# A change to a kernel

A Trainium2 kernel in raw Bass. Each change is traced through the code before it is run; then its result is given, and at the end why.

## The inputs

From the reference program:

~~~python
D_MODEL = 1024
BATCH = 1
SEQ = 256
DEPTH = 2
GRID_W = 64
Q_BLOCK = 128
HEAD_DIM = 64
ROPE_THETA = 10000.0
EPS = 1e-6
NEG_INF = -1e30
A_HEADS = 8
A_KV_HEADS = 2
B_HEADS = 8
B_BRANCHES = ((128, 1), (512, 4), (2048, 16))
NUM_BUCKETS = 32
REL_MAX_DISTANCE = 1024
C_HEADS = 16
C_Q_RANK = 256
C_KV_RANK = 128
C_NOPE_DIM = 64
C_ROPE_DIM = 32
C_V_DIM = 64
D_FF = 4 * D_MODEL
A_Q_W = A_HEADS * HEAD_DIM
A_KV_W = A_KV_HEADS * HEAD_DIM
B_W = B_HEADS * HEAD_DIM
AB_IN_W = A_Q_W + 2 * A_KV_W + 3 * B_W
AB_OUT_IN = A_Q_W + B_W
C_DOWN_W = C_Q_RANK + C_KV_RANK + C_ROPE_DIM
C_QK_DIM = C_NOPE_DIM + C_ROPE_DIM
C_OUT_IN = C_HEADS * C_V_DIM
N_EVEN = (DEPTH + 1) // 2
N_ODD = DEPTH // 2
N_MIXERS = 4
RMS_EPS = 1e-6
D_FF_2 = ((8 * D_MODEL // 3 + 255) // 256) * 256
DA_HEAD_DIM = 64
DA_HEADS = D_MODEL // (2 * DA_HEAD_DIM)
DA_QBLOCK = 128
RT_HEADS = 4
RT_KEY_DIM = D_MODEL // RT_HEADS
RT_VAL_DIM = 2 * RT_KEY_DIM
RT_CHUNK = 128
SG_WIDTH = 3 * D_MODEL
SG_GROUPS = 8
def setup_inputs(seed=0):
    out = dict(first_inputs(seed))
    for name, value in second_inputs(seed + 1).items():
        if name != "x":
            out[name + "_2"] = value
    return out
def setup_inputs(seed=0):
    import zlib
    import numpy as np
    out = dict(_drawn_inputs(seed))
    spreads = {}
    factors = {'norm_mix_g': 4.603,
     'a_q_norm_g': 8.0,
     'a_k_norm_g': 8.0,
     'c_q_norm_g': 8.0,
     'c_kv_norm_g': 4.633,
     'ffn1_norm_2': 3.913,
     'ffn2_norm_2': 5.488,
     'da_q_gain_2': 7.313,
     'da_k_gain_2': 7.709,
     'da_subln_2': 10.739,
     'rt_subln_2': 58.045}
    for name, (base, spread) in spreads.items():
        noise = np.random.default_rng([zlib.crc32(name.encode()), seed]).standard_normal(out[name].shape)
        drawn = base * np.exp(spread * noise) if base else spread * noise
        out[name] = __import__('jax').numpy.asarray(drawn.astype(out[name].dtype))
    for name, factor in factors.items():
        out[name] = (out[name] * factor).astype(out[name].dtype)
    return out
~~~

## The kernel

This version passes the check below. Parts that the changes do not touch are left out, as marked.

~~~python
from contextlib import ExitStack
import math
import numpy as np
import concourse.bass as bass
from concourse import mybir
F32 = mybir.dt.float32
F32R = mybir.dt.float32r
BF16 = mybir.dt.bfloat16
ALU = mybir.AluOpType
ACT = mybir.ActivationFunctionType
AX_X = mybir.AxisListType.X
P = 128
T = 256
TB = T // P
D = 1024
KC = D // P
SLAB = 2048
IN_W = SLAB // KC
OUT_K = SLAB // D
RAW = 6
SPLIT = 3
EPS = 1e-6
WARM = 9
FINAL_Q = 4
HD = 64
A_HEADS, B_HEADS, C_HEADS, DA_HEADS, RT_HEADS = 8, 8, 16, 8, 4
C_NOPE, C_ROPE, C_RANK = 64, 32, 256
C_QK = C_NOPE + C_ROPE
# ... lines 29 to 44 left out
FIRST = {}
# ... lines 46 to 80 left out
C_ID, C_ONES, C_BLK, C_ROTA, C_ROTC, C_FLIP = (k * P for k in range(6))
C_HOT = 6 * P
C_CNT = C_HOT + REL
# ... lines 84 to 89 stand in the diff
    return static if i is None else i * step + static
def program(nc, weights, x, gains, columns, consts, rel_bias, lam, rope_gain, scratch, out):
    with ExitStack() as ctx:
        def sb(name, shape, dt=F32):
            return ctx.enter_context(nc.sbuf_tensor(name, shape, dt))
# ... lines 95 to 97 left out
        whi = sb("whi", [P, SPLIT, SLAB], F32R)
        wlo = sb("wlo", [P, SPLIT, SLAB], F32R)
        h = sb("h", [P, TB, D])
        xn = sb("xn", [P, TB * D])
        xhl = sb("xhl", [P, KC, 2, T], F32R)
        xh, xl = xhl[:, :, 0, :], xhl[:, :, 1, :]
        hid = sb("hid", [P, 3, 2 * T])
        hidh = sb("hidh", [P, 3, 2, T], F32R)
# ... lines 106 to 112 stand in the diff
        first_cols, ident = first_in[:, 0:KC], first_in[:, KC:KC + P]
        zero = sb("zero", [P, 512], BF16)
# ... lines 115 to 122 left out
        rstd8 = sb("rstd8", [P, 2, 8])
# ... lines 124 to 128 left out
        rstd = sb("rstd", [P, TB])
        mx = sb("mx", [P, 4, TB])
        nmx = sb("nmx", [P, 4, TB])
        den = sb("den", [P, 4, TB])
# ... lines 133 to 139 stand in the diff
        up = [ups[:, k, :] for k in range(4)]
        accs = ctx.enter_context(nc.psum_tensor("accs", [P, 4, 512], F32))
# ... lines 142 to 144 left out
        slab_used = sem("slab_used")
# ... lines 146 to 148 left out
        tabs_loaded = sem("tabs_loaded")
# ... lines 150 to 164 left out
        def S(name):
            if name not in SEMS:
                SEMS[name] = sem(name)
            return SEMS[name]
        def W(part, n, k, lo, hi, width=IN_W):
            return part[:, n % SPLIT, k * width + lo:k * width + hi]
        def first_high(act, part):
            half = slice(part * SLAB // 2, (part + 1) * SLAB // 2)
# ... lines 173 to 176 left out
            nc.scalar.copy(whi[:, 0, half], raw[:, 0, half]).then_inc(S("first_half") if part == 0 else hi_ready, 1)
        def first_low(dve, part):
            half = slice(part * SLAB // 2, (part + 1) * SLAB // 2)
# ... lines 180 to 185 left out
        def split_high(act, m, i=None):
            act.wait_ge(raw_loaded[m % RAW], after(16 * (m // RAW + 1), i, 16))
            if m >= SPLIT:
                act.wait_ge(slab_used, after(m - SPLIT + 1, i, RAW))
            nc.scalar.copy(whi[:, m % SPLIT, :], raw[:, m % RAW, :]).then_inc(hi_ready, 1)
        def split_low(dve, m, i=None):
            dve.wait_ge(hi_ready, after(m + 1, i, RAW))
            nc.vector.tensor_tensor(wlo[:, m % SPLIT, :], raw[:, m % RAW, :],
                                    whi[:, m % SPLIT, :].bitcast(F32),
                                    ALU.subtract).then_inc(lo_ready, 1)
        def three(out_ap, sh, sl, mh, ml, first, last):
            nc.tensor.matmul(out_ap, sh, mh, start=first, stop=False)
            nc.tensor.matmul(out_ap, sh, ml, start=False, stop=False)
            return nc.tensor.matmul(out_ap, sl, mh, start=False, stop=last)
        def project_features(n, bank, blocks=(0, 1)):
# ... lines 201 to 216 left out
        def project_wide(n, banks, blocks=(0, 1)):
            for j in blocks:
                bank = banks[j]
# ... lines 220 to 227 left out
        def project_tokens(n, bank, lo=0, hi=IN_W, blocks=range(TB)):
# ... lines 229 to 235 left out
        def project_out(n, fh, fl, first=False, last=False, blocks=range(TB), halves=range(2),
                        rows=range(OUT_K)):
# ... lines 238 to 270 left out
        def first_tokens(pe, n, q, bank):
            def part(t, first, low):
                for k in range(first, first + 4):
                    dst = bank[:, t * T:(t + 1) * T]
# ... lines 275 to 436 left out
        def bring_table(function):
            slot = int(function == ACT.Exp)
            nc.scalar.activation(table_sb[:, slot:slot + 1], eps[:, :], function)
# ... lines 440 to 592 left out
        def spread(dst, column):
            heads = column.shape[1]
# ... lines 595 to 601 left out
        sub_o = sb("sub_o", [P, 2 * T])[:, :]
# ... lines 603 to 651 left out
        def feed_tensor(pe, name, kind, s, i, per):
# ... lines 653 to 661 left out
            else:
                pe.wait_ge(S("feed_hidden_low"), after(FED[name] + g + 1, i, per))
                project_out(n, lambda k: hidh[:, g % per, k, :], lambda k: hidl[:, g % per, k, :],
                            first=g == 0 and i is None).then_inc(slab_used, 1)
# ... lines 666 to 744 left out
        def area(chunk, n):
            return big[:, chunk * T:(chunk + n) * T].rearrange("p (c n) -> p c n", n=T)
        qa, ka, qb, kb_ = area(0, 4), area(4, 1), area(5, 4), area(9, 4)
        va = big[:, 13 * T:14 * T].rearrange("p (t n) -> p t n", t=TB)
        vb = big[:, 14 * T:18 * T].rearrange("p (t n) -> p t n", t=TB)
# ... lines 750 to 758 stand in the diff
        HEADS = A_HEADS + B_HEADS
        AB_PAIRS = HEADS // 2
        A_PAIRS = A_HEADS // 2
        rope_rows = tabs[:, T:2 * T]
# ... lines 763 to 782 left out
        def head_bank(u):
            return up[u % 2]
# ... lines 785 to 791 left out
        def ab_tensor(pe):
# ... lines 793 to 848 left out
            def turn(u):
# ... lines 850 to 925 left out
        def ab_scalar(act):
# ... lines 927 to 934 left out
            def root(i):
                act.wait_ge(S("ab_sums"), i + 1)
                act.wait_ge(S("scale_ready"), SCALES.index("ab_eps") + 1)
                g = GROUPS[KINDS[i]]
                for t in range(TB):
                    ins = nc.scalar.activation(std8[:, i % 2, g * t:g * t + g], sums8[:, i % 2, g * t:g * t + g],
                                               ACT.Sqrt, bias=eps_ab[:, t:t + 1], scale=1.0 / HD)
                ins.then_inc(S("ab_std"), 1)
# ... lines 943 to 946 left out
            def v_copy(s, dst, lo):
                act.wait_ge(slab_used, n_ab + s + 1)
                act.wait_ge(rstd_ready, ROOTS[0] + 1)
                for t in range(TB):
                    ins = nc.scalar.activation(dst[:, t, :], ab_bank(s)[:, t * T + lo:(t + 1) * T], ACT.Copy,
                                               scale=rstd[:, t:t + 1])
                ins.then_inc(S("ab_v"), 1)
# ... lines 954 to 1010 left out
        def ab_vector(dve):
# ... lines 1012 to 1030 left out
            def roped(i):
# ... lines 1032 to 1035 left out
                unit, cross, dst = (by_head(tok_view(tile, kind)) for tile in (unit_tok, cross_tok, roped_tok))
# ... lines 1037 to 1040 left out
                cos, sin = (rope_tab[:, at + k, :, :].unsqueeze(2).broadcast_to([P, TB, g, HD]) for k in range(2))
# ... lines 1042 to 1049 left out
            def plain(i):
                s = (3, 4, 6, 7)[i]
                at = 2 * (i >= 2)
                dst = (qb, kb_)[i % 2][:, at:at + 2, :]
# ... lines 1054 to 1108 left out
            for c in range(1, 8):
                front(2 * c)
                front(2 * c + 1)
                if c == 1:
                    dve.wait_ge(S("rope_ready"), 7)
                    nc.vector.tensor_tensor(roped_tok, roped_tok, cross_tok, ALU.add).then_inc(S("ab_roped"), 1)
# ... lines 1115 to 1127 left out
        def table_vector(dve):
            dve.wait_ge(S("rel_table"), 1)
            nc.vector.scalar_tensor_tensor(tab_sb[:, :], up[3][:, :], 8.0, cnt_sb[:, :],
                                           ALU.mult, ALU.add).then_inc(S("rel_sum"), 1)
# ... lines 1132 to 1136 left out
        n_c = FIRST["c_in"]
        n_co = FIRST["c_out"]
        C_BASE = A_HEADS + B_HEADS
        cqh, cql, ckh, ckl = hidh[:, 0, :, :], hidl[:, 0, :, :], hidh[:, 1, 0, :], hidl[:, 1, 0, :]
# ... lines 1141 to 1165 stand in the diff
                for m in range(2):
                    j = 2 * w + m
                    mm = three(bank[:, m * T:(m + 1) * T], whi[:, n % SPLIT, j * P:(j + 1) * P],
                               wlo[:, n % SPLIT, j * P:(j + 1) * P], ckh, ckl, True, True)
                return mm
            def vals(t, hf, bank):
                n = n_c + 3
# ... lines 1173 to 1194 stand in the diff
                for kb in range(TB):
                    for b in range(TB):
                        mm = nc.tensor.transpose(turn_bank[:, kb * T + b * P:kb * T + (b + 1) * P],
                                                 prob4[:, u % 4, b * T + kb * P:b * T + (kb + 1) * P], ident)
                mm.then_inc(S("att_turned"), 1)
# ... lines 1200 to 1205 stand in the diff
                        mm = nc.tensor.matmul(value_bank[half(m), 0:T], vc[:, kb, 64 * u:64 * u + 64],
                                              hid[:, m, kb * T:(kb + 1) * T], start=kb == 0, stop=kb == TB - 1)
                        if kb == TB - 1:
                            mm.then_inc(S("att_o"), 1)
            def out_piece(s, t, half_):
                return project_out(n_co + s, *features(2 * s), first=s == 0, blocks=(t,), halves=(half_,))
            first_tokens(pe, n_c, 2, accs[:, 0, :]).then_inc(slab_used, 1)
# ... lines 1213 to 1283 stand in the diff
            turn(10)
            scores(6)
            turn(11)
            pe.wait_ge(lo_ready, n_co + 2)
            pe.wait_ge(S("att_o_low"), C_BASE // 2 + 4)
# ... lines 1289 to 1298 left out
            pe.wait_ge(lo_ready, n_co + 3)
            pe.wait_ge(S("att_o_low"), C_BASE // 2 + 6)
# ... lines 1301 to 1305 left out
            last_slabs(pe, n_co + 2, features(4), features(6), 3, begun=True,
                       ready=lambda: pe.wait_ge(S("att_o_low"), C_BASE // 2 + 8))
        def c_scalar(act):
            def gained(dst, src, column):
                return nc.scalar.activation(dst, src, ACT.Copy, scale=cols[:, column:column + 1])
            def root(i):
                act.wait_ge(S("c_sq"), i + 1)
                for t in range(TB):
# ... lines 1314 to 1324 stand in the diff
                    act.wait_ge(S("att_turned"), C_BASE + u - 3)
                for b in range(TB):
                    nc.scalar.activation(prob4[:, u % 4, b * T:(b + 1) * T], head_bank(u)[:, b * T:(b + 1) * T],
                                         ACT.Exp, bias=nmx[:, u % 4, b:b + 1], scale=scale_c[:, b:b + 1],
                                         accum_out=den[:, u % 4, b:b + 1]).then_inc(S("att_exp"), 1)
            def turned_copy(u):
                act.wait_ge(S("att_turned"), C_BASE + u + 1)
                act.wait_ge(S("att_o"), C_BASE + u - 1)
                nc.scalar.copy(hid[:, u % 2, :], turn_bank[:, :]).then_inc(S("att_turned_copy"), 1)
            def o_high(c):
                act.wait_ge(S("att_o"), C_BASE + 2 * c + 2)
                nc.scalar.copy(xh[:, c, :], value_bank[:, 0:T]).then_inc(S("att_o_high"), 1)
            split_high(act, n_c + 2)
            raw_root_scalar(act, 2)
            act.wait_ge(slab_used, n_c + 1)
            nc.scalar.copy(cq_tok, accs[:, 0, :]).then_inc(S("c_down"), 1)
            split_high(act, n_c + 3)
            act.wait_ge(S("c_turned"), 1)
# ... lines 1343 to 1345 left out
            act.wait_ge(slab_used, n_c + 2)
            for t in range(TB):
                ins = nc.scalar.activation(c_junk[:, t * P:(t + 1) * P], accs[:, 1, t * T:t * T + P], ACT.Square,
                                           accum_out=c_sums[:, 0, t:t + 1])
# ... lines 1350 to 1441 stand in the diff
                                        ALU.max).then_inc(S("att_max"), 1)
# ... lines 1443 to 1445 left out
            def back(u):
                dve.wait_ge(S("att_exp"), TB * (C_BASE + u + 1))
                nc.vector.reciprocal(rden[:, u % 4, :], den[:, u % 4, :]).then_inc(S("att_rden"), 1)
                dve.wait_ge(S("att_rden"), C_BASE + u + 1)
# ... lines 1450 to 1453 left out
            def o_low(c):
                dve.wait_ge(S("att_o_high"), C_BASE // 2 + c + 1)
# ... lines 1456 to 1461 left out
            split_low(dve, n_c + 2)
            dve.wait_ge(S("c_xh"), 1)
            for c in range(2):
                ins = nc.vector.scalar_tensor_tensor(cql[:, c, :], up[0][:, c * T:(c + 1) * T],
# ... lines 1466 to 1502 stand in the diff
            front(2)
            front(3)
# ... lines 1505 to 1518 stand in the diff
            o_low(2)
            back(7)
            split_low(dve, n_co)
            front(8)
            front(9)
# ... lines 1524 to 1538 stand in the diff
        PAIRS = DA_HEADS // 2
# ... lines 1540 to 1719 left out
            def v_copy(p):
                act.wait_ge(slab_used, n_d + 3 * p + 3)
                if p >= 2:
                    act.wait_ge(S("d_values"), 2 * (p - 1))
                act.wait_ge(rstd_ready, ROOTS[6] + 1)
                for t in range(TB):
                    ins = nc.scalar.activation(vd[:, p % 2, t, :], v_bank[:, t * T:(t + 1) * T], ACT.Copy,
                                               scale=rstd[:, t:t + 1])
                ins.then_inc(S("d_v"), 1)
# ... lines 1729 to 1736 left out
            def root(p, t):
                act.wait_ge(S("d_sums"), 2 * p + t + 1)
                act.wait_ge(S("scale_ready"), SCALES.index("eps") + 1)
                nc.scalar.activation(std8[:, t, :], ssum8[:, t, :], ACT.Sqrt, bias=eps_raw[:, t:t + 1],
                                     scale=1.0 / HD).then_inc(S("d_std"), 1)
# ... lines 1742 to 2216 left out
        def _(pool):
# ... lines 2218 to 2220 left out
            pool.dma_start(rope_rows[:, :], rope_gain.broadcast_to([P, 4 * HD])).then_inc(S("rope_rows"), 16)
            pool.wait_ge(x_loaded[1], 16)
            pool.dma_start(rel_sb[:, :].rearrange("p (c h) -> p c h", h=B_HEADS),
                           rel_bias.unsqueeze(1).broadcast_to([NB, COPIES, B_HEADS])).then_inc(S("rel_loaded"), 16)
            pool.dma_start(hot_sb, consts[0:NB, C_HOT:C_HOT + REL]).then_inc(S("rel_loaded"), 16)
            pool.dma_start(cnt_sb, consts[:, C_CNT:C_CNT + REL]).then_inc(S("rel_loaded"), 16)
# ... lines 2227 to 2234 left out
            pool.dma_start(lamb[:, :], lam.broadcast_to([P, 4 * HD])).then_inc(lam_loaded, 16)
            pool.wait_ge(S("rel_sum"), 1)
            spread_to = bass.AP(scratch.tensor, 0, [[REL, P], [COPIES * B_HEADS * REL, B_HEADS], [1, REL]])
            pool.dma_start(spread_to, tab_sb.unsqueeze(1).broadcast_to([P, B_HEADS, REL])).then_inc(S("rel_stored"), 16)
            unit, cross, dst = (by_head(tok_view(tile, "q1")) for tile in (unit_tok, cross_tok, roped_tok))
            cos, sin = (rope_tab[:, k, :, :].unsqueeze(2).broadcast_to([P, TB, 4, HD]) for k in range(2))
# ... lines 2241 to 2244 left out
            nc.gpsimd.tensor_tensor(dst, unit, cos, ALU.mult).then_inc(S("rope_ready"), 1)
            for lo in (0, HD // 2):
                nc.gpsimd.tensor_tensor(cross[:, :, :, lo:lo + HD // 2], unit[:, :, :, HD // 2 - lo:HD - lo],
                                        sin[:, :, :, lo:lo + HD // 2], ALU.mult).then_inc(S("rope_ready"), 1)
            pool.wait_ge(S("rope_ready"), 7)
            pool.wait_ge(S("rel_stored"), 16)
# ... lines 2251 to 2257 stand in the diff
                pool.dma_start(gain[:, :], gains[s:s + 1, :].broadcast_to([P, D])).then_inc(gain_loaded, 16)
                if q == 2:
                    c_pool(pool)
                if q == FINAL_Q:
                    pool.wait_ge(S("feed_hidden_low"), FED["mlp1"] + 1)
                    pool.dma_start(final_gain, gains[4:5, :].broadcast_to([P, D])).then_inc(S("final_gain"), 16)
# ... lines 2264 to 2275 left out
                    for t, lo, hi in PIECES:
# ... lines 2277 to 2283 stand in the diff
                        nc.gpsimd.tensor_scalar(slope_dist[:, u % 2, :], dist, 8.0 * 2.0 ** (-8.0 * (u + 1) / DA_HEADS),
                                                None, ALU.mult).then_inc(S("d_slope"), 1)
                if q == 6:
                    pool.wait_ge(S("d_slope"), DA_HEADS)
                    pool.dma_start(tabs[:, :], consts[:, C_DEC:C_ALL]).then_inc(S("decay_loaded"), 16)
        @block.scalar
        def _(act):
# ... lines 2291 to 2294 left out
            act.dma_start(tabs[:, 0:T], consts[:, C_TAB:C_TAB + T]).then_inc(S("rope_loaded"), 16)
# ... lines 2296 to 2316 left out
        def _(dve):
# ... lines 2318 to 2324 stand in the diff
            c_vector(dve)
# ... lines 2326 to 2341 left out
            for k, lo in enumerate((512, 768)):
                if k == 0:
                    dve.wait_ge(slab_used, SLABS)
                nc.vector.scalar_tensor_tensor(h[:, 1, lo:lo + 256], accs[:, 3, lo - 512:lo - 256],
                                               scale_out[:, SCALED[9] % 2, 1:2],
                                               h[:, 1, lo:lo + 256], ALU.mult, ALU.add).then_inc(h_ready, 1)
        @block.tensor
        def _(pe):
            pe.wait_ge(filled, 1)
# ... lines 2351 to 2357 stand in the diff
            run_feed_tensor(pe, "swi0", "swi", FINAL_Q, 5)
# ... lines 2359 to 2379 left out
def constants():
# ... lines 2381 to 2396 left out
    ang = np.concatenate([angles(t // 64, HD // 2), angles(t % 64, HD // 2)], axis=-1)
    angc = angles(t, C_ROPE)
    p = np.arange(P)
    turn = np.arange(HD)
# ... lines 2401 to 2408 stand in the diff
        at = C_TAB + 4 * T + b * P
        c[:, at:at + width] = np.where(gap >= 0, -gap, -1e30)
# ... lines 2411 to 2416 left out
def in_slabs(w):
    n = w.shape[1] // IN_W
    return w.reshape(KC, P, n, IN_W).transpose(2, 1, 0, 3).reshape(n, P, SLAB)
# ... lines 2420 to 2424 left out
def feed_order(ins, outs):
    order = []
    for g in range(len(outs) + 1):
        if g < len(outs):
            order += [part[g] for part in ins]
        if g >= 1:
# ... lines 2431 to 2437 stand in the diff
    wq = w[:, 0:512].reshape(D, A_HEADS, HD)[:, a_order].reshape(D, 512)
    part = list(in_slabs(np.concatenate([wq, w[:, 512:]], axis=1)))
    slabs += [part[k] for k in (2, 0, 1, 3, 5, 7, 4, 6, 8)]
    w = i["ab_w_out"][0]
    wa = w[0:512].reshape(A_HEADS, HD, D)[a_order].reshape(512, D)
    slabs += list(out_slabs(np.concatenate([wa, w[512:]], axis=0)))
    def mlp(k):
        return feed_order([in_slabs(i["mlp_w1"][k])], out_slabs(i["mlp_w2"][k]))
    def swi(win, wout):
# ... lines 2447 to 2460 stand in the diff
    slabs += mlp(1)
    slabs += swi(i["ffn1_w_in_2"][0], i["ffn1_w_out_2"][0])
# ... lines 2463 to 2486 left out
    def rows(g):
# ... lines 2488 to 2504 left out
~~~

## The check

Each version is built for the chip and then run in the instruction-level simulator with its race detector on. The run must end, and the outputs must be finite and agree with the reference within bounds. A version can fail by a data race, a semaphore race, a deadlock, NaN or inf, wrong values, a read of memory that it has not written, or a refusal by the build. The simulator fills memory that was never written with NaN and refuses most reads of bytes that still belong to an earlier tile.

## Change 1, to the kernel above

~~~diff
--- before.py
+++ after.py
@@ -84,6 +84,7 @@
 C_TAB = C_CNT + REL
 C_DEC = C_TAB + 4 * T + TB * T
 C_ALL = C_DEC + RT_HEADS * TB * T
+KR_TAB = 4 * T + T + P
 G_AQ, G_AK, G_CQ, G_CKV, G_DQ, G_DK, G_SUB, G_RT = 0, 1, 2, 4, 5, 6, 7, 8
 G_ALL = G_RT + RT_HEADS * RT_DV // P
 def after(static, i, step):
@@ -106,7 +107,6 @@
         hidl = sb("hidl", [P, 3, 2, T], F32R)
         big = sb("big", [P, 40 * T])
         gain = sb("gain", [P, D])
-        rotc = sb("rotc", [P, P])[:, :]
         tabs = sb("tabs", [P, 2048])
         cols = sb("cols", [P, G_ALL])
         first_in = sb("first_in", [P, KC + P])
@@ -133,7 +133,8 @@
         rden = sb("rden", [P, 4, TB])
         rlam = sb("rlam", [P, 2, TB])
         ls = sb("ls", [P, 8])
-        cosC, sinC = (tabs[:, k * T:(k + 1) * T] for k in (2, 3))
+        q_turns = tabs[:, 2 * T:4 * T].rearrange("p (m n) -> p m n", m=2)
+        kr_turns = tabs[:, KR_TAB:6 * T].rearrange("p (t n) -> p t n", t=TB)
         lamb = tabs[:, 6 * T:7 * T]
         decay = tabs[:, 0:RT_HEADS * TB * T].rearrange("p (h n) -> p h n", h=RT_HEADS)
         ups = ctx.enter_context(nc.psum_tensor("ups", [P, 4, 512], F32))
@@ -750,9 +751,8 @@
         toep = big[:, 18 * T:18 * T + B_HEADS * WIN].rearrange("p (h n) -> p h n", h=B_HEADS)
         def half(u):
             return slice(64 * (u % 2), 64 * (u % 2) + 64)
-        qc, kc, qr_c = area(0, 8), area(8, 8), area(16, 4)
-        kr_c, kr_cos = big[:, 20 * T:21 * T], big[:, 21 * T:22 * T]
-        q_cos = area(22, 2)
+        q_full, k_full = area(0, C_HEADS), area(C_HEADS, C_HEADS)
+        k_sides = k_full.rearrange("p (c m) n -> p c m n", m=2)
         vc = big[:, 32 * T:40 * T].rearrange("p (t n) -> p t n", t=TB)
         n_ab = FIRST["ab_in"]
         n_abo = FIRST["ab_out"]
@@ -1141,25 +1141,23 @@
         cq_tok = xn[:, 0:2 * T]
         ckv_tok = xn[:, 2 * T:4 * T].rearrange("p (t n) -> p t n", t=TB)
         c_junk = xn[:, 4 * T:5 * T]
-        kr_rows = xn[:, 6 * T:7 * T]
-        q_ropes = hid[:, 2, :]
+        kr_terms = hid[:, 2, 0:TB * 2 * C_ROPE].rearrange("p (t n) -> p t n", t=TB)
         scale_c = sb("scale_c", [P, TB])
         c_sums = sb("c_sums", [P, 2, TB])
         def c_tensor(pe):
             def down_turn(dst, tok):
                 for c in range(2):
                     for t in range(TB):
-                        mm = nc.tensor.transpose(dst[:, c * T + t * P:c * T + (t + 1) * P],
+                        mm = nc.tensor.transpose(dst[c][:, t * P:(t + 1) * P],
                                                  tok[:, t * T + c * P:t * T + (c + 1) * P], ident)
                 return mm
-            def queries(s, w, bank):
+            def queries(w, bank):
+                n = n_c + (2 if w < 4 else 4)
                 for m in range(2):
-                    j = 2 * w + m
+                    j = 2 * (w % 4) + m
                     for k in range(2):
-                        mm = three(bank[:, m * T:(m + 1) * T],
-                                   W(whi, n_c + s, k, j * P, (j + 1) * P, 768),
-                                   W(wlo, n_c + s, k, j * P, (j + 1) * P, 768),
-                                   cqh[:, k, :], cql[:, k, :], k == 0, k == 1)
+                        mm = three(bank[:, m * T:(m + 1) * T], W(whi, n, k, j * P, (j + 1) * P, D),
+                                   W(wlo, n, k, j * P, (j + 1) * P, D), cqh[:, k, :], cql[:, k, :], k == 0, k == 1)
                 return mm
             def keys(w, bank):
                 n = n_c + 3
@@ -1173,22 +1171,19 @@
                 sl = slice(1024 + hf * 512, 1536 + hf * 512)
                 return three(bank, ckh[:, t * P:(t + 1) * P], ckl[:, t * P:(t + 1) * P],
                              whi[:, n % SPLIT, sl], wlo[:, n % SPLIT, sl], True, True)
-            def query_turn(s, bank):
-                pe.wait_ge(S("c_taken"), (1, 7)[s])
-                nc.tensor.matmul(bank, rotc, q_ropes, start=True, stop=True).then_inc(S("c_qrot"), 1)
             def scores(c):
-                if c >= 1:
-                    pe.wait_ge(S("att_exp"), TB * (C_BASE + 2 * c))
-                for b in range(TB):
-                    for m in range(2):
-                        nc.tensor.matmul(head_bank(m)[:, b * T:(b + 1) * T], qc[half(m), c, b * P:(b + 1) * P],
-                                         kc[half(m), c, :], start=True, stop=False)
-                    for m in range(2):
-                        rows = slice(64 * m + 32 * (c % 2), 64 * m + 32 * (c % 2) + C_ROPE)
-                        mm = nc.tensor.matmul(head_bank(m)[:, b * T:(b + 1) * T], qr_c[rows, c // 2, b * P:(b + 1) * P],
-                                              kr_c[rows, :], start=False, stop=True)
-                        if b == 1:
-                            mm.then_inc(S("att_scores"), 1)
+                pe.wait_ge(S("c_q_taken"), c + 1)
+                pe.wait_ge(S("c_k_taken"), c // 2 + 1)
+                if c == 1:
+                    pe.wait_ge(S("c_kr_spread"), 32)
+                for m in range(2):
+                    if c >= 1:
+                        pe.wait_ge(S("att_exp"), TB * (C_BASE + 2 * c - 1 + m))
+                    for b in range(TB):
+                        mm = nc.tensor.matmul(head_bank(m)[:, b * T:(b + 1) * T],
+                                              q_full[:, 2 * c + m, b * P:(b + 1) * P], k_full[:, 2 * c + m, :],
+                                              start=True, stop=True)
+                    mm.then_inc(S("att_scores"), 1)
             def turn(u):
                 pe.wait_ge(S("att_probs"), TB * (C_BASE + u + 1))
                 pe.wait_ge(S("att_turned_copy"), C_BASE + u)
@@ -1200,6 +1195,8 @@
             def values(c):
                 pe.wait_ge(S("att_turned_copy"), C_BASE + 2 * c + 2)
                 pe.wait_ge(S("att_o_low"), C_BASE // 2 + c)
+                if c in (0, 4):
+                    pe.wait_ge(S("c_v_taken"), 2 if c == 0 else 4)
                 for kb in range(TB):
                     for m in range(2):
                         u = 2 * c + m
@@ -1213,71 +1210,69 @@
             pe.wait_ge(lo_ready, n_c + 2)
             project_tokens(n_c + 1, accs[:, 1, :], blocks=(0,))
             pe.wait_ge(S("c_down"), 1)
-            down_turn(up[0], cq_tok).then_inc(S("c_turned"), 1)
+            down_turn((up[0][:, 0:T], up[0][:, T:2 * T]), cq_tok).then_inc(S("c_turned"), 1)
             project_tokens(n_c + 1, accs[:, 1, :], blocks=(1,)).then_inc(slab_used, 1)
             pe.wait_ge(lo_ready, n_c + 3)
             pe.wait_ge(S("c_xl"), 1)
-            queries(2, 2, accs[:, 2, :]).then_inc(S("c_q"), 1)
-            queries(2, 0, accs[:, 3, :]).then_inc(S("c_q"), 1)
+            queries(0, accs[:, 2, :]).then_inc(S("c_q"), 1)
+            queries(1, accs[:, 3, :]).then_inc(S("c_q"), 1)
+            queries(2, accs[:, 0, :]).then_inc(S("c_q"), 1)
             pe.wait_ge(S("c_down"), 2)
-            down_turn(up[1], xn[:, 2 * T:4 * T]).then_inc(S("c_turned"), 1)
-            queries(2, 1, accs[:, 0, :]).then_inc(slab_used, 1)
-            pe.wait_ge(S("c_kr"), 1)
-            nc.tensor.matmul(up[3][:, 0:T], rotc, kr_rows, start=True, stop=True).then_inc(S("c_krot"), 1)
-            query_turn(0, up[2])
+            down_turn((up[1][:, 0:T], up[2][:, 0:T]), xn[:, 2 * T:4 * T]).then_inc(S("c_turned"), 1)
+            pe.wait_ge(S("c_q_taken"), 1)
+            queries(3, accs[:, 2, :]).then_inc(slab_used, 1)
             pe.wait_ge(lo_ready, n_c + 4)
             pe.wait_ge(S("c_xl"), 2)
-            keys(0, accs[:, 1, :]).then_inc(S("c_q"), 1)
-            pe.wait_ge(S("c_taken"), 1)
-            vals(0, 0, accs[:, 2, :]).then_inc(S("c_q"), 1)
-            pe.wait_ge(S("c_taken"), 2)
-            vals(1, 0, accs[:, 3, :]).then_inc(S("c_q"), 1)
-            pe.wait_ge(S("c_taken"), 3)
-            pe.wait_ge(S("c_qrope"), 1)
-            pe.wait_ge(S("c_krope"), 1)
+            keys(0, accs[:, 1, :]).then_inc(S("c_k"), 1)
+            pe.wait_ge(S("c_q_taken"), 2)
+            vals(0, 0, accs[:, 3, :]).then_inc(S("c_v"), 1)
+            pe.wait_ge(S("c_q_taken"), 3)
+            vals(1, 0, accs[:, 0, :]).then_inc(S("c_v"), 1)
+            pe.wait_ge(S("c_kr"), 2)
             scores(0)
-            pe.wait_ge(S("c_taken"), 4)
-            keys(1, accs[:, 0, :]).then_inc(S("c_q"), 1)
-            keys(2, accs[:, 1, :]).then_inc(S("c_q"), 1)
-            pe.wait_ge(S("c_v"), 1)
-            vals(0, 1, accs[:, 2, :]).then_inc(S("c_q"), 1)
+            pe.wait_ge(S("c_k_taken"), 1)
+            keys(1, accs[:, 1, :]).then_inc(S("c_k"), 1)
+            pe.wait_ge(S("c_q_taken"), 4)
+            vals(0, 1, accs[:, 2, :]).then_inc(S("c_v"), 1)
+            pe.wait_ge(S("c_v_taken"), 1)
+            keys(2, accs[:, 3, :]).then_inc(S("c_k"), 1)
             turn(0)
             scores(1)
             turn(1)
             pe.wait_ge(lo_ready, n_c + 5)
-            pe.wait_ge(S("c_v"), 2)
-            queries(4, 2, accs[:, 3, :]).then_inc(S("c_q"), 1)
+            pe.wait_ge(S("c_v_taken"), 2)
+            queries(4, accs[:, 0, :]).then_inc(S("c_q"), 1)
             values(0)
-            pe.wait_ge(S("c_taken"), 5)
-            queries(4, 0, accs[:, 0, :]).then_inc(S("c_q"), 1)
             turn(2)
             scores(2)
             turn(3)
-            pe.wait_ge(S("c_v"), 3)
-            keys(3, accs[:, 2, :]).then_inc(S("c_q"), 1)
+            queries(5, accs[:, 1, :]).then_inc(S("c_q"), 1)
             values(1)
-            query_turn(1, accs[:, 1, :])
+            pe.wait_ge(S("c_v_taken"), 3)
+            queries(6, accs[:, 2, :]).then_inc(S("c_q"), 1)
             turn(4)
             scores(3)
             turn(5)
-            vals(1, 1, accs[:, 3, :]).then_inc(slab_used, 1)
+            pe.wait_ge(S("c_q_taken"), 6)
+            keys(3, accs[:, 1, :]).then_inc(S("c_k"), 1)
+            vals(1, 1, accs[:, 0, :]).then_inc(slab_used, 1)
             values(2)
-            pe.wait_ge(S("c_taken"), 8)
-            queries(4, 1, accs[:, 0, :]).then_inc(slab_used, 1)
+            pe.wait_ge(S("c_k_taken"), 3)
+            queries(7, accs[:, 3, :]).then_inc(slab_used, 1)
             turn(6)
-            pe.wait_ge(S("c_qrope"), 2)
             scores(4)
             turn(7)
             pe.wait_ge(lo_ready, n_co + 1)
-            pe.wait_ge(S("c_taken"), 10)
             pe.wait_ge(S("att_o_low"), C_BASE // 2 + 2)
+            pe.wait_ge(S("c_v_taken"), 4)
             out_piece(0, 0, 0)
             values(3)
+            pe.wait_ge(S("c_k_taken"), 4)
             out_piece(0, 0, 1)
             turn(8)
             scores(5)
             turn(9)
-            pe.wait_ge(S("c_v"), 4)
+            pe.wait_ge(S("c_q_taken"), 8)
             out_piece(0, 1, 0)
             values(4)
             out_piece(0, 1, 1).then_inc(slab_used, 1)
@@ -1314,11 +1309,21 @@
                     ins = nc.scalar.activation(std8[:, i, t:t + 1], c_sums[:, i, t:t + 1], ACT.Sqrt,
                                                bias=eps_ab[:, t:t + 1], scale=1.0 / (C_RANK if i else P))
                 ins.then_inc(S("c_std"), 1)
-            def ropes(bank):
-                nc.scalar.copy(q_ropes, bank).then_inc(S("c_taken"), 1)
-            def heads(dst, first, bank):
-                nc.scalar.copy(dst[:, first:first + 2, :], bank.rearrange("p (c n) -> p c n", c=2)
-                               ).then_inc(S("c_taken"), 1)
+            def take_keys(w, bank):
+                if w < 3:
+                    act.wait_ge(S("c_k"), w + 1)
+                else:
+                    act.wait_ge(S("c_k"), 4)
+                for m in range(2):
+                    ins = nc.scalar.copy(k_sides[half(m), 2 * w:2 * w + 2, m, :],
+                                         bank[half(m), :].rearrange("p (c n) -> p c n", c=2))
+                ins.then_inc(S("c_k_taken"), 1)
+            def take_values(t, hf, bank):
+                if t == 1 and hf == 1:
+                    act.wait_ge(slab_used, n_c + 4)
+                else:
+                    act.wait_ge(S("c_v"), 2 * hf + t + 1)
+                nc.scalar.copy(vc[:, t, hf * 512:hf * 512 + 512], bank).then_inc(S("c_v_taken"), 1)
             def exps(u):
                 act.wait_ge(S("att_neg_max"), C_BASE + u + 1)
                 if u >= 4:
@@ -1350,92 +1355,71 @@
             ins.then_inc(S("c_sq"), 1)
             act.wait_ge(S("scale_ready"), SCALES.index("c_eps") + 1)
             root(0)
-            act.wait_ge(S("c_q"), 1)
-            ropes(accs[:, 2, :])
             act.wait_ge(S("c_down"), 1)
             for t in range(TB):
-                ins = nc.scalar.activation(xn[:, (5 + 2 * t) * T:(6 + 2 * t) * T], cq_tok[:, t * T:(t + 1) * T], ACT.Square,
-                                           accum_out=c_sums[:, 1, t:t + 1])
+                ins = nc.scalar.activation(xn[:, (5 + 2 * t) * T:(6 + 2 * t) * T], cq_tok[:, t * T:(t + 1) * T],
+                                           ACT.Square, accum_out=c_sums[:, 1, t:t + 1])
             ins.then_inc(S("c_sq"), 1)
+            root(1)
+            bring_table(ACT.Exp)
             act.wait_ge(S("c_turned"), 2)
-            nc.scalar.copy(kr_rows, up[1][:, T:2 * T]).then_inc(S("c_kr"), 1)
             gained(ckh, up[1][:, 0:T], G_CKV).then_inc(S("c_xh"), 1)
-            root(1)
-            act.wait_ge(S("c_q"), 2)
-            heads(qc, 0, accs[:, 3, :])
-            bring_table(ACT.Exp)
-            act.wait_ge(S("c_q"), 3)
-            heads(kc, 0, accs[:, 1, :])
-            act.wait_ge(slab_used, n_c + 3)
-            heads(qc, 2, accs[:, 0, :])
-            split_high(act, n_c + 4)
+            nc.scalar.copy(k_sides[half(1), 0, 0, :], up[2][half(1), 0:T]).then_inc(S("c_kr"), 1)
+            nc.scalar.copy(k_sides[half(0), 0, 1, :], up[2][half(0), 0:T]).then_inc(S("c_kr"), 1)
+            take_keys(0, accs[:, 1, :])
+            take_values(0, 0, accs[:, 3, :])
+            take_values(1, 0, accs[:, 0, :])
             exps(0)
             exps(1)
-            act.wait_ge(S("c_q"), 6)
-            heads(kc, 2, accs[:, 0, :])
+            split_high(act, n_c + 4)
             turned_copy(0)
+            take_keys(1, accs[:, 1, :])
             turned_copy(1)
             exps(2)
             exps(3)
-            act.wait_ge(S("c_q"), 7)
-            heads(kc, 4, accs[:, 1, :])
+            take_values(0, 1, accs[:, 2, :])
             o_high(0)
-            act.wait_ge(S("c_q"), 9)
-            act.wait_ge(S("c_qrope"), 1)
-            ropes(accs[:, 3, :])
             turned_copy(2)
+            take_keys(2, accs[:, 3, :])
             turned_copy(3)
             exps(4)
             exps(5)
             o_high(1)
             turned_copy(4)
-            act.wait_ge(S("c_q"), 10)
-            heads(qc, 4, accs[:, 0, :])
             split_high(act, n_co)
             turned_copy(5)
             exps(6)
             exps(7)
+            take_keys(3, accs[:, 1, :])
+            take_values(1, 1, accs[:, 0, :])
             o_high(2)
             turned_copy(6)
-            act.wait_ge(S("c_q"), 11)
-            heads(kc, 6, accs[:, 2, :])
-            act.wait_ge(slab_used, n_c + 5)
-            heads(qc, 6, accs[:, 0, :])
+            split_high(act, n_co + 1)
             for c in range(4, 8):
                 turned_copy(2 * c - 1)
                 exps(2 * c)
                 exps(2 * c + 1)
                 o_high(c - 1)
                 turned_copy(2 * c)
-                if c < 7:
-                    split_high(act, n_co + c - 3)
+                if c in (4, 6):
+                    split_high(act, n_co + c // 2)
             turned_copy(15)
             o_high(7)
             split_high(act, n_co + 4)
         def c_pool(pool):
-            pool.wait_ge(tabs_loaded, 32)
-            wide_cos = cosC.unsqueeze(1).broadcast_to([P, 2, T])
-            wide_q = q_ropes.rearrange("p (c n) -> p c n", c=2)
-            pool.wait_ge(S("c_taken"), 1)
-            nc.gpsimd.tensor_tensor(q_cos, wide_q, wide_cos, ALU.mult).then_inc(S("c_cos"), 1)
-            pool.wait_ge(S("c_kr"), 1)
-            nc.gpsimd.tensor_tensor(kr_cos, kr_rows, cosC, ALU.mult).then_inc(S("c_cos"), 1)
-            pool.wait_ge(S("c_taken"), 7)
-            nc.gpsimd.tensor_tensor(q_cos, wide_q, wide_cos, ALU.mult).then_inc(S("c_cos"), 1)
+            for m in range(2):
+                pool.wait_ge(S("c_kr"), m + 1)
+                pool.dma_start(k_sides[half(1 - m), 1:8, m, :],
+                               k_sides[half(1 - m), 0:1, m, :].broadcast_to([64, 7, T])
+                               ).then_inc(S("c_kr_spread"), 16)
         def c_vector(dve):
-            def query_rope(s, bank):
-                dve.wait_ge(S("c_qrot"), s + 1)
-                dve.wait_ge(S("c_qrope") if s else S("c_krope"), 1)
-                turned_q = bank.rearrange("p (c n) -> p c n", c=2)
-                cross = sub_o.rearrange("p (c n) -> p c n", c=2)
-                nc.vector.tensor_tensor(cross, turned_q, sinC.unsqueeze(1).broadcast_to([P, 2, T]), ALU.mult
-                                        ).then_inc(S("c_qmul"), 1)
-                dve.wait_ge(S("c_qmul"), s + 1)
-                dve.wait_ge(S("c_cos"), 1 + 2 * s)
-                nc.vector.tensor_tensor(qr_c[:, 2 * s:2 * s + 2, :], q_cos, cross, ALU.add
-                                        ).then_inc(S("c_qrope"), 1)
-            def v_copy(t, hf, bank):
-                nc.vector.tensor_copy(vc[:, t, hf * 512:hf * 512 + 512], bank).then_inc(S("c_v"), 1)
+            def take_queries(w, bank):
+                if w in (3, 7):
+                    dve.wait_ge(slab_used, n_c + (3 if w == 3 else 5))
+                else:
+                    dve.wait_ge(S("c_q"), w + 1 - (w > 3))
+                nc.vector.tensor_tensor(q_full[:, 2 * w:2 * w + 2, :], bank.rearrange("p (c n) -> p c n", c=2),
+                                        q_turns, ALU.mult).then_inc(S("c_q_taken"), 1)
             def front(u):
                 dve.wait_ge(S("att_scores"), C_BASE + u + 1)
                 nc.vector.tensor_reduce(mx[:, u % 4, :], head_bank(u).rearrange("p (b n) -> p b n", b=TB), AX_X,
@@ -1466,37 +1450,40 @@
                                                      cols[:, G_CQ + c:G_CQ + c + 1], cqh[:, c, :].bitcast(F32),
                                                      ALU.mult, ALU.subtract)
             ins.then_inc(S("c_xl"), 1)
+            split_low(dve, n_c + 3)
+            dve.wait_ge(S("c_sq"), 1)
+            for t in range(TB):
+                nc.vector.scalar_tensor_tensor(kr_terms[:, t, :], accs[:, 1, t * T + P:t * T + P + 2 * C_ROPE],
+                                               rstd[:, t:t + 1], kr_turns[:, t, :], ALU.mult, ALU.mult
+                                               ).then_inc(S("c_kr_terms"), 1)
+            dve.wait_ge(S("c_kr_terms"), TB)
+            for t in range(TB):
+                cos_part, sin_part = (kr_terms[:, t, k * C_ROPE:(k + 1) * C_ROPE].unsqueeze(1).broadcast_to(
+                    [P, 4, C_ROPE]) for k in range(2))
+                nc.vector.tensor_tensor(ckv_tok[:, t, P:T].rearrange("p (r n) -> p r n", r=4), cos_part, sin_part,
+                                        ALU.add)
             dve.wait_ge(S("c_std"), 1)
             nc.vector.reciprocal(rstd8[:, 0, 0:TB], std8[:, 0, 0:TB]).then_inc(S("c_rstd"), 1)
             dve.wait_ge(S("c_rstd"), 1)
             for t in range(TB):
-                nc.vector.tensor_scalar(ckv_tok[:, t, 0:P], accs[:, 1, t * T:t * T + P], rstd8[:, 0, t:t + 1], None,
-                                        ALU.mult)
-                ins = nc.vector.tensor_scalar(ckv_tok[:, t, P:T], accs[:, 1, t * T + P:(t + 1) * T],
-                                              rstd[:, t:t + 1], None, ALU.mult)
+                ins = nc.vector.tensor_scalar(ckv_tok[:, t, 0:P], accs[:, 1, t * T:t * T + P], rstd8[:, 0, t:t + 1],
+                                              None, ALU.mult)
             ins.then_inc(S("c_down"), 1)
-            split_low(dve, n_c + 3)
+            take_queries(0, accs[:, 2, :])
+            take_queries(1, accs[:, 3, :])
             dve.wait_ge(S("c_xh"), 2)
             nc.vector.scalar_tensor_tensor(ckl, up[1][:, 0:T], cols[:, G_CKV:G_CKV + 1], ckh.bitcast(F32),
                                            ALU.mult, ALU.subtract).then_inc(S("c_xl"), 1)
-            dve.wait_ge(S("c_krot"), 1)
-            nc.vector.tensor_tensor(sub_o[:, T:2 * T], up[3][:, 0:T], sinC, ALU.mult).then_inc(S("c_kmul"), 1)
-            dve.wait_ge(S("c_kmul"), 1)
-            dve.wait_ge(S("c_cos"), 2)
-            nc.vector.tensor_tensor(kr_c, kr_cos, sub_o[:, T:2 * T], ALU.add).then_inc(S("c_krope"), 1)
-            query_rope(0, up[2])
+            take_queries(2, accs[:, 0, :])
+            take_queries(3, accs[:, 2, :])
             dve.wait_ge(S("c_std"), 2)
             nc.vector.reciprocal(rstd8[:, 1, 0:TB], std8[:, 1, 0:TB]).then_inc(S("c_rstd"), 1)
             dve.wait_ge(S("c_rstd"), 2)
             nc.vector.tensor_scalar(scale_c[:, :], rstd8[:, 1, 0:TB], C_QK ** -0.5, None, ALU.mult
                                     ).then_inc(S("c_rstd"), 1)
             dve.wait_ge(S("c_rstd"), 3)
-            dve.wait_ge(S("c_q"), 4)
-            v_copy(0, 0, accs[:, 2, :])
             front(0)
             front(1)
-            dve.wait_ge(S("c_q"), 5)
-            v_copy(1, 0, accs[:, 3, :])
             back(0)
             back(1)
             split_low(dve, n_c + 4)
@@ -1505,14 +1492,14 @@
             back(2)
             o_low(0)
             back(3)
-            dve.wait_ge(S("c_q"), 8)
-            v_copy(0, 1, accs[:, 2, :])
+            take_queries(4, accs[:, 0, :])
             front(4)
             front(5)
             back(4)
             o_low(1)
             back(5)
-            query_rope(1, accs[:, 1, :])
+            take_queries(5, accs[:, 1, :])
+            take_queries(6, accs[:, 2, :])
             front(6)
             front(7)
             back(6)
@@ -1524,15 +1511,16 @@
             back(8)
             o_low(3)
             back(9)
-            dve.wait_ge(slab_used, n_c + 4)
-            v_copy(1, 1, accs[:, 3, :])
+            take_queries(7, accs[:, 3, :])
+            split_low(dve, n_co + 1)
             for c in range(5, 8):
                 front(2 * c)
                 front(2 * c + 1)
                 back(2 * c)
                 o_low(c - 1)
                 back(2 * c + 1)
-                split_low(dve, n_co + c - 4)
+                if c != 6:
+                    split_low(dve, n_co + (2 if c == 5 else 3))
             o_low(7)
         n_d = FIRST["da_in"]
         n_do = FIRST["da_out"]
@@ -2251,7 +2239,6 @@
             diagonals = bass.AP(scratch.tensor, P - 1, [[B_HEADS * REL - 1, P], [REL, B_HEADS], [1, WIN]])
             pool.dma_start(toep, diagonals).then_inc(S("rel_read"), 16)
             pool.dma_start(tabs[:, 2 * T:C_DEC - C_TAB], consts[:, C_TAB + 2 * T:C_DEC]).then_inc(tabs_loaded, 16)
-            pool.dma_start(rotc, consts[:, C_ROTC:C_ROTC + P]).then_inc(tabs_loaded, 16)
             for q in range(1, 10):
                 pool.wait_ge(xn_ready, 3 * q)
                 s = q if q < FINAL_Q else q + 1
@@ -2277,7 +2264,7 @@
                         nc.gpsimd.tensor_scalar(h[:, t, lo:hi], h_gained[:, t, lo:hi], final_rstd[:, t:t + 1], None,
                                                 ALU.mult).then_inc(h_ready, 1)
                 if q == 5:
-                    pool.wait_ge(tabs_loaded, 32)
+                    pool.wait_ge(tabs_loaded, 16)
                     for u in range(DA_HEADS):
                         if u >= 2:
                             pool.wait_ge(S("d_biased"), 4 * (u - 1))
@@ -2318,7 +2305,7 @@
             norm_vector(dve, 0, 0, FIRST["ab_in"])
             ab_vector(dve)
             dve.wait_ge(cols_loaded, 16)
-            dve.wait_ge(tabs_loaded, 32)
+            dve.wait_ge(tabs_loaded, 16)
             norm_vector(dve, 1, 1, FIRST["mlp0"], 0)
             run_feed(dve, "mlp0", "mlp", feed_vector)
             norm_vector(dve, 2, 2, FIRST["c_in"], 1)
@@ -2351,7 +2338,6 @@
             stay_warm(WARM)
             pe.wait_ge(mats_loaded, 16)
             ab_tensor(pe)
-            pe.wait_ge(tabs_loaded, 32)
             run_feed_tensor(pe, "mlp0", "mlp", 1, 2)
             c_tensor(pe)
             run_feed_tensor(pe, "mlp1", "mlp", 3, FINAL_Q)
@@ -2401,8 +2387,14 @@
     signed = np.where(turn < HD // 2, -1.0, 1.0)
     for k, table in enumerate([np.cos(ang)[:, turn % 32], np.sin(ang)[:, turn % 32] * signed]):
         c[:, C_TAB + k * P:C_TAB + (k + 1) * P] = table.reshape(TB, P, HD).transpose(1, 0, 2).reshape(P, TB * HD)
-    for k, table in enumerate([np.cos(angc)[:, p % 16], np.sin(angc)[:, p % 16]]):
-        c[:, C_TAB + (2 + k) * T:C_TAB + (3 + k) * T] = table.T
+    turn = np.arange(C_ROPE)
+    cosc = np.cos(angc)[:, turn % 16]
+    sinc = np.sin(angc)[:, turn % 16] * np.where(turn < C_ROPE // 2, -1.0, 1.0)
+    ones = np.ones((T, C_NOPE))
+    for k, table in enumerate([[ones, cosc, sinc], [cosc, sinc, ones]]):
+        c[:, C_TAB + (2 + k) * T:C_TAB + (3 + k) * T] = np.concatenate(table, axis=1).T
+    c[:, C_TAB + KR_TAB:C_TAB + 6 * T] = np.stack([cosc, sinc], axis=1).reshape(
+        TB, P, 2, C_ROPE).transpose(1, 0, 2, 3).reshape(P, TB * 2 * C_ROPE)
     for b in range(TB):
         width = (b + 1) * P
         gap = (b * P + p)[:, None] - t[None, 0:width]
@@ -2431,7 +2423,6 @@
             order.append(outs[g - 1])
     return order
 def pack(i):
-    zeros = np.zeros
     a_order = np.arange(A_HEADS).reshape(2, 4).T.reshape(-1)
     slabs = []
     w = i["ab_w_in"][0]
@@ -2447,14 +2438,14 @@
         return feed_order([in_slabs(win[:, :D_FF2]), in_slabs(win[:, D_FF2:])], out_slabs(wout))
     slabs += mlp(0)
     w = i["c_w_down"][0]
-    slabs += list(in_slabs(np.concatenate([w[:, 0:384]] + [w[:, 384:416]] * 4, axis=1)))
-    w = i["c_w_uq"][0].reshape(2, P, 2, 8, C_QK)
-    queries = []
-    for s in range(2):
-        part = np.concatenate([w[:, :, s, :, 0:C_NOPE].reshape(2, P, 512),
-                               w[:, :, s][:, :, [0, 2, 1, 3, 4, 6, 5, 7], C_NOPE:].reshape(2, P, 256)], axis=2)
-        part = part.transpose(1, 0, 2).reshape(P, 1536)
-        queries.append(np.concatenate([part, zeros((P, SLAB - 1536), np.float32)], axis=1))
+    swapped = (np.arange(C_ROPE) + C_ROPE // 2) % C_ROPE
+    kr = w[:, 384:416]
+    slabs += list(in_slabs(np.concatenate([w[:, 0:384], kr, kr[:, swapped], kr, kr[:, swapped]], axis=1)))
+    w = i["c_w_uq"][0].reshape(2, P, C_HEADS, C_QK)
+    nope, rope = w[..., 0:C_NOPE], w[..., C_NOPE:]
+    full = np.stack([np.concatenate([nope, rope, rope[..., swapped]], axis=3)[:, :, 0::2],
+                     np.concatenate([rope, rope[..., swapped], nope], axis=3)[:, :, 1::2]], axis=3)
+    queries = list(full.reshape(2, P, 2, D).transpose(2, 1, 0, 3).reshape(2, P, SLAB))
     w = i["c_w_ukv"][0].reshape(P, C_HEADS, 2 * HD)
     slabs += [queries[0], np.concatenate([w[:, :, 0:HD].reshape(P, D), w[:, :, HD:].reshape(P, D)], axis=1), queries[1]]
     slabs += list(out_slabs(i["c_w_out"][0]))
~~~

### Trace

1. Hunks in order.
 - `KR_TAB = 4 * T + T + P`. The tile `rotc` is removed. `cosC, sinC` become `q_turns` (tabs 2T:4T) and `kr_turns` (tabs KR_TAB:6T).
 - `qc, kc, qr_c, kr_c, kr_cos, q_cos` become `q_full` (big 0:16T), `k_full` (16T:32T) and the view `k_sides`.
 - `c_tensor`: queries come as 128 rows per head, scores as one matmul per head and block, and `query_turn` is gone. New semaphores are `c_q_taken`, `c_k`, `c_k_taken`, `c_v_taken`, `c_kr_spread`, `c_kr_terms`, with a new order over `accs` 0..3 and `up` 0..2.
 - `c_scalar`: `take_keys`, `take_values`, the key rope copies, moved `split_high` calls. `c_pool`: two SBUF DMAs. `c_vector`: `kr_terms`, `take_queries`, moved `split_low` calls.
 - `tabs_loaded` drops from 32 to 16; `constants()` and `pack()` build new tables and weights.

2. Tables. With T=256, KR_TAB=1408. The distance table writes 4T + b*P with width (b+1)*P, so b=1 covers 1152:1408 and stops where KR begins. 1408:1536 is 128 columns, which is TB x 64. `stack([cosc, sinc], axis=1)` reshaped to (TB, P, 2, 32) and transposed gives column t*64 + k*32 + j, as `kr_turns[:, t, :]` reads it. The DMA `tabs[:, 2 * T:C_DEC - C_TAB]` reaches 6T, so all of it is loaded. The second increment of `tabs_loaded` left with the rotc DMA, and the printed waits all become 16.

3. Rope algebra. Even heads hold [nope, rope, swapped] times [1, cos, sin]; odd heads hold [rope, swapped, nope] times [cos, sin, 1]. `sinc` is negative for j<16 and `swapped` is (j+16)%32, so rope*cos + swapped*sin is the rotation. The key holds the rotated `kr` twice in the rope half, so the dot product sums both parts. The key itself: `accs[:, 1, t*T+P : +64]` is [kr, swapped], multiplied by rstd and [cos, sin], then the two halves are added and repeated 4 times over 128 columns.

4. Packing. `full` is (2, P, 8, 2, 128); `reshape(2, P, 2, D).transpose(2, 1, 0, 3)` gives column k*1024 + local head*128. `W(whi, n, k, j * P, ..., D)` with j = 2*(w%4)+m takes head 2w+m. For `keys(w)`, rows 0:64 are head 2j and rows 64:128 head 2j+1; `k_sides[half(m), 2 * w:2 * w + 2, m, :]` puts even nope in the low half and odd in the high half, matching the query rows.

5. Key spread. ACT writes pair 0 from `up[2]`, giving `c_kr` 1 then 2. Pool waits m+1 and copies half(1-m) to pairs 1..7. Destination: 64 partitions, 7 runs of 256 at step 512; no element is named twice, and dim 0 alone moves partitions, the form the Trainium skill requires of SBUF DMAs. Two DMAs share `c_kr_spread`; could 32 arrive early? It is the full sum of both, so no. `take_keys` writes the opposite partition half, so no bytes are shared.

6. `c_q` counting. Queries 0,1,2 give 1,2,3; 4,5,6 give 4,5,6. `w + 1 - (w > 3)` yields 4,5,6 for those. w=3 and w=7 use `slab_used` n_c+3 and n_c+5; `vals(1, 1)` gives n_c+4 between them. Each release falls after the last use of that slab: keys(3) precedes vals(1,1).

7. Accumulator banks.
 - accs0: cq copy (`c_down` 1), queries(2), vals(1,0) after `c_q_taken` 3, queries(4) after `c_v_taken` 2, vals(1,1) after `c_q_taken` 6, out_piece after `c_v_taken` 4.
 - accs1: keys(0) after `c_down` 2, keys(1) after `c_k_taken` 1, queries(5) behind the `c_k_taken` 2 wait in scores(2), keys(3) after `c_q_taken` 6, out_piece after `c_k_taken` 4.
 - accs2: queries(0), queries(3) after taken 1, vals(0,1) after taken 4, queries(6) after `c_v_taken` 3.
 - accs3: queries(1), vals(0,0) after taken 2, keys(2) after `c_v_taken` 1, queries(7) after `c_k_taken` 3.
 - Final pieces on 2 and 3 follow `c_q_taken` 8. No access meets an unreleased bank.

8. `up` banks. `up[0]` is read up to `c_xl` 1, `up[1]` up to `c_xl` 2, `up[2]` up to `c_kr` 2; scores(0) stands after all three. scores(1), m=0, waits `att_exp` 2*(16+1)=34, which is exps(0) complete; m=1 waits 36.

9. Deadlock, start. DVE posts `c_down` 2 before take_queries(0); PE then transposes and reaches queries(3) after taken 1. DVE waits `c_xh` 2, which ACT posts after `c_turned` 2. ACT's take_keys(0) needs keys(0), which needs `c_xl` 2. The chain advances. ACT's exps(0) comes after take_values(1,0), whose vals precede scores(0).

10. Deadlock, middle and end.
 - PE's lo_ready n_c+5 needs split_low after back(1); ACT's split_high(n_c+4) stands before turned_copy(0), so it is reached.
 - `c_q_taken` 6 before keys(3): DVE does take 5 and 6 after back(5), while PE has issued turn(5). Then front(6) has scores(3) behind it.
 - take_queries(7) after back(9): queries(7) was issued before turn(6).
 - split_high(n_co+3) at c=6 needs slab_used n_co+1, from `out_piece(0, 1, 1)` before scores(6). DVE takes n_co+2 at c=5 and n_co+3 at c=7; `last_slabs` waits only then. Order n_c+4, n_co, +1, +2, +3 is the same on both engines.

11. `kr_terms` in hid chunk 2 was feed data. The write waits `c_sq` 1, which follows ACT's `slab_used` n_c+2, after all mlp0 matmuls on PE. `ckv_tok` in xn is covered likewise. The sum instructions carry no increment, but the later tensor_scalar on the in-order VectorE posts `c_down`; the RAW on `kr_terms` has `wait_ge(S("c_kr_terms"), TB)`.

12. Is `rstd` ordered for `kr_terms`? The former read stood behind `c_std` 1, which ACT posts after `scale_ready`; the new read stands behind `c_sq` 1, posted before that wait. The Trainium skill says VectorE's drain does not make a same-engine read-after-write safe without a semaphore. The VectorE lines that write `rstd` and derive the eps scale, with any wait between, are left out; at least split_low and two more instructions lie between. This stays open, with no printed fault.

13. Old `big` contents: toep and AB values end well before c_in. WAR is carried by the same PE chain through `c_kr` and `c_q`. The removed `rotc`, `zeros` and the old value of the reassigned `turn` have no printed later use.

14. Weighing: layouts, counts, banks and the queue walk all close. The riskiest new access is the spread DMA into `k_full`, closed by `pe.wait_ge(S("c_kr_spread"), 32)`. The remaining doubt is the earlier `rstd` read, a data race if the unprinted lines lack a wait. The version is expected to pass.

Verdict before the run: it passes the check (chance of passing: 77 in 100).

### Result

The version passed the check. It also gave the right result on a Trainium2 chip.

## Why change 1 passed

A near version failed with a data race:

~~~text
PsumBankConflict: PSUM bank conflict (core 0): DVE READ(ups) and the earlier Activation READ(ups) both use PSUM bank 1, partitions 0-31, and nothing orders them: the earlier instruction is Activation instruction #212 and engine DVE is only synchronized with Activation instructions through #210.
Prior Instruction I-631 : ACT TensorCopy out=[dt.float32@big_set+4352:[[10240, 64], [1, 256]]] in=[dt.float32@ups_set+768:[[2048, 64], [1, 256]]]  update:S[c_kr]++1
[cut]
~~~

From that version to this one:

~~~diff
--- before.py
+++ after.py
@@ -1149,5 +1149,5 @@
                 for c in range(2):
                     for t in range(TB):
-                        mm = nc.tensor.transpose(dst[:, c * T + t * P:c * T + (t + 1) * P],
+                        mm = nc.tensor.transpose(dst[c][:, t * P:(t + 1) * P],
                                                  tok[:, t * T + c * P:t * T + (c + 1) * P], ident)
                 return mm
@@ -1211,5 +1211,5 @@
             project_tokens(n_c + 1, accs[:, 1, :], blocks=(0,))
             pe.wait_ge(S("c_down"), 1)
-            down_turn(up[0], cq_tok).then_inc(S("c_turned"), 1)
+            down_turn((up[0][:, 0:T], up[0][:, T:2 * T]), cq_tok).then_inc(S("c_turned"), 1)
             project_tokens(n_c + 1, accs[:, 1, :], blocks=(1,)).then_inc(slab_used, 1)
             pe.wait_ge(lo_ready, n_c + 3)
@@ -1219,5 +1219,5 @@
             queries(2, accs[:, 0, :]).then_inc(S("c_q"), 1)
             pe.wait_ge(S("c_down"), 2)
-            down_turn(up[1], xn[:, 2 * T:4 * T]).then_inc(S("c_turned"), 1)
+            down_turn((up[1][:, 0:T], up[2][:, 0:T]), xn[:, 2 * T:4 * T]).then_inc(S("c_turned"), 1)
             pe.wait_ge(S("c_q_taken"), 1)
             queries(3, accs[:, 2, :]).then_inc(slab_used, 1)
@@ -1365,6 +1365,6 @@
             act.wait_ge(S("c_turned"), 2)
             gained(ckh, up[1][:, 0:T], G_CKV).then_inc(S("c_xh"), 1)
-            nc.scalar.copy(k_sides[half(1), 0, 0, :], up[1][half(1), T:2 * T]).then_inc(S("c_kr"), 1)
-            nc.scalar.copy(k_sides[half(0), 0, 1, :], up[1][half(0), T:2 * T]).then_inc(S("c_kr"), 1)
+            nc.scalar.copy(k_sides[half(1), 0, 0, :], up[2][half(1), 0:T]).then_inc(S("c_kr"), 1)
+            nc.scalar.copy(k_sides[half(0), 0, 1, :], up[2][half(0), 0:T]).then_inc(S("c_kr"), 1)
             take_keys(0, accs[:, 1, :])
             take_values(0, 0, accs[:, 3, :])
~~~

The easiest place to break was PSUM bank 1, where ScalarE and VectorE both read the turned key data. VectorE computes `ckl` from `up[1][:, 0:T]` after `dve.wait_ge(S("c_xh"), 2)`. That count is posted by `gained(ckh, up[1][:, 0:T], G_CKV)`, before the two rope-key copies, so it does not order those copies.

In the near version both copies read `up[1][half(...), T:2 * T]`, which is the same bank at other columns. The message names the second copy: input `ups_set+768` is 512 + 256, bank 1 at column T. Output `big_set+4352` is 17 × 256, slot 1 of `k_full`, in the low partition half. It is instruction #212, while VectorE was synchronized only through #210, likely the `gained` copy. The message as cut does not show the VectorE read. The `ckl` line is the only printed VectorE read of that bank that can come before the copies end, since the odd `front` reads wait for scores issued after `c_kr` 2.

The passing version turns that half into `up[2][:, 0:T]` and copies from there, so the two copies and the `ckl` line read different banks. `pe.wait_ge(S("c_kr"), 2)` then holds the tensor engine's next work, from `scores(0)` on, until the copies are done.

The message supplies the checker's rule. The Trainium skill's PSUM page says two engines on one bank and quadrant collide even when both only read.

The trace in hindsight. The forecast was right. Step 8 came closest: it puts `up[1]`'s last read at `c_xl` 2 and `up[2]`'s at `c_kr` 2. It used them only to release banks to the tensor engine and never asked whether ScalarE and VectorE might read one bank together.

Step 2 is false in "the printed waits all become 16": of four printed waits at 32, two become 16 and two, in `c_pool` and before `run_feed_tensor(pe, "mlp0", ...)`, are removed. Step 14's "riskiest new access is the spread DMA" is not borne out: the near version failed at bank 1.

Steps 7 (the output pieces' banks), 12 and 13 rested partly on left-out lines. The pass settles step 12's `rstd` doubt for the check; the chip's right result shows no harm there in that run.

To carry over. When a change lets ScalarE and VectorE both take data from PSUM, check every pair of reads by bank and quadrant, not by columns, and see whether the semaphore between them is posted after the last read of that bank or only after an earlier one.
